# A change to a kernel

A Trainium2 kernel in raw Bass. Each change is traced through the code before it is run; then its result is given, and at the end why.

## The inputs

From the reference program:

~~~python
D_MODEL = 1024
BATCH = 1
SEQ = 1024
DEPTH = 1
GRID_W = 64
CTX_LEN = 256
HY_WIDTH = 512
HY_ORDER = 2
HY_COLS = (HY_ORDER + 1) * HY_WIDTH
S5_WIDTH = 512
S5_GROUP = 16
S5_GROUPS = S5_WIDTH // S5_GROUP
S5_STATE = 64
MIX_WIDTH = HY_WIDTH + S5_WIDTH
IN_COLS = HY_COLS + S5_WIDTH
SHORT_CONV = 3
POS_EMB_DIM = 33
FILTER_WIDTH = 64
FILTER_OUT = HY_ORDER * 2 * HY_WIDTH
DECAY_FAST = 0.3
DECAY_SLOW = 1.5
DECAY_TARGET = 1e-2
N_EXPERTS = 16
EXPERT_FF = 2816
CAPACITY_FACTOR = 2
N_MOD = 6
NORM_EPS = 1e-6
kernel_name = "hybrid_hyena_s5_ec_dit_block"
~~~

The reference program's inputs, by name, type and shape:

~~~text
x: float32 [1, 1024, 1024]
c: float32 [1, 1024]
ctx: float32 [1, 256, 1024]
c_ctx: float32 [1024]
mod_w: float32 [1, 1024, 6144]
mod_b: float32 [1, 6144]
norm1_g: float32 [1, 1024]
norm2_g: float32 [1, 1024]
w_in: float32 [1, 1024, 2048]
w_out: float32 [1, 1024, 1024]
conv_w: float32 [1, 3, 1536]
conv_b: float32 [1, 1536]
hy_w1: float32 [1, 33, 64]
hy_b1: float32 [1, 64]
hy_freq: float32 [1, 2, 64]
hy_w2: float32 [1, 64, 64]
hy_b2: float32 [1, 64]
hy_w3: float32 [1, 64, 2048]
hy_b3: float32 [1, 2048]
hy_bias: float32 [1, 2, 512]
s5_lam_re: float32 [1, 2, 32, 64]
s5_lam_im: float32 [1, 2, 32, 64]
s5_log_step: float32 [1, 2, 32]
s5_b_re: float32 [1, 2, 32, 64, 16]
s5_b_im: float32 [1, 2, 32, 64, 16]
s5_c_re: float32 [1, 2, 32, 16, 64]
s5_c_im: float32 [1, 2, 32, 16, 64]
s5_d: float32 [1, 512]
s5_glu_w: float32 [1, 512, 512]
s5_glu_b: float32 [1, 512]
router_w: float32 [1, 1024, 16]
ex_w_gate: float32 [1, 16, 1024, 2816]
ex_w_up: float32 [1, 16, 1024, 2816]
ex_w_down: float32 [1, 16, 2816, 1024]
final_g: float32 [1024]
~~~

## The kernel

This version passes the check below. Parts that the changes do not touch are left out, as marked.

~~~python
import math
from contextlib import ExitStack
import concourse.bass as bass
import numpy as np
from concourse import mybir
F32 = mybir.dt.float32
F32R = mybir.dt.float32r
I32 = mybir.dt.int32
U32 = mybir.dt.uint32
ALU = mybir.AluOpType
ACT = mybir.ActivationFunctionType
AX = mybir.AxisListType
P = 128
D = 1024
# ... lines 15 to 17 left out
KD = D // P
# ... lines 19 to 37 left out
ROWS = {"c": (0, 8), "c_ctx": (8, 8), "norm1": (16, 8), "conv": (24, 36), "conv_b": (60, 12),
        "d": (72, 4), "glu_b": (76, 4), "mod_b": (80, 16)}
# ... lines 40 to 67 left out
    tt = np.linspace(0.0, 1.0, SEQ, dtype=np.float32)[t].astype(np.float64)
# ... lines 69 to 80 left out
        self.eng, self.sem, self.n = eng, sem, 0
# ... lines 82 to 85 left out
def bcast(ap, shape):
    return ap.unsqueeze(len(shape) - 1).to_broadcast(shape)
class Core:
    def __init__(self, nc, ctx, ins, consts, out):
        self.nc, self.ctx, self.i, self.c, self.out = nc, ctx, ins, consts, out
        self.base = -(-nc.sbuf_base // 32) * 32
        self.arena = ctx.enter_context(nc.sbuf_tensor("arena", [P, 206 * 256], F32))
        self.ps = ctx.enter_context(nc.psum_tensor("psum", [P, 8, 512], F32))
        a = self.arena
        kb = 256
        def at(first, n, start=0):
            return a[:, int((start + first) * kb):int((start + first) * kb) + int(n * kb)]
        self.at = at
# ... lines 99 to 105 left out
        self.bc = at(176, 20).rearrange("p (b n) -> p b n", b=5)
        small = at(196, 8)
        self.cols = small[:, 0:NROWS]
        self.mod_cols = small[:, 96:128].rearrange("p (j w) -> p j w", w=2)
        self.ident = small[:, 128:256]
        self.ones = small[:, 256:384]
        self.rstd = small[:, 384:400]
        self.inv_col = small[:, 400:404]
        self.scale1 = small[:, 404:420].rearrange("p (w k) -> p w k", w=2)
# ... lines 115 to 120 stand in the diff
        s5p = at(204, 2)
        self.steps = s5p[:, 0:NEXP + CH]
        self.tau8, self.r8 = s5p[:, 192:224], s5p[:, 224:256]
        dram = lambda name, *shape: nc.dram_tensor(name, shape, F32).ap()
        self.s5_in, self.s5_out = dram("scratch_s5_in", 4, P, 2048), dram("scratch_s5_out", 4, P, 2048)
# ... lines 126 to 132 stand in the diff
        self.h2 = nc.dram_tensor("scratch_h2", (SEQ, D), F32).ap()
        self.moe = nc.dram_tensor("scratch_moe", (SEQ, D), F32).ap()
        self.stage_sems = []
        kept = lambda name: ctx.enter_context(nc.semaphore(name))
# ... lines 137 to 141 left out
        self.w_in_first = self.over("p_wraw0", 128, 4, F32).rearrange("p (k n) -> p k n", k=KD)
    def over(self, name, first, n, dtype=F32R):
        return self.nc.alloc_sbuf_tensor_at(name, [P, n * 256], dtype, offset=self.base + int(first * 1024))[:, :]
    def sem(self, name):
        self.stage_sems.append(self.nc.alloc_semaphore(name=name))
        return self.stage_sems[-1]
# ... lines 148 to 152 left out
def prepare(k):
    nc, ps = k.nc, k.ps
    NC = 2 * PAIRS
    QA = 4
    NU, NSLOT = 24, 3
    tt, ts, stt = nc.vector.tensor_tensor, nc.vector.tensor_scalar, nc.vector.scalar_tensor_tensor
# ... lines 159 to 175 left out
    both_high = [k.over(f"a_bothhigh{order}", at, 4) for order, at in enumerate((166.5, 88))]
    both_low = [k.over(f"a_bothlow{order}", at, 4) for order, at in enumerate((68, 84))]
    decay = k.at(92, 16).rearrange("p (j c) -> p j c", j=8)
    wbuf = k.at(108, 24).rearrange("p (s n) -> p s n", s=NSLOT)
    mod_rows = k.at(132, 4).rearrange("p (s n) -> p s n", s=2)
    silu_c = k.at(136, 1).rearrange("p (k m) -> p k m", k=KD)
# ... lines 182 to 205 left out
    wmod = k.i["mod_w"].rearrange("l (k p) n -> p (l k) n", p=P)
    loaded, ready, turned, silu, colsd, hload, hmm, hready, sine, sload, rload, spread, sturned, bturned, brawd, ctd, bbd = (
        k.sem("a_" + n) for n in ("rows", "const", "turned", "silu", "cols", "hload", "hmm", "hready", "sine", "sload", "rload", "spread",
# ... lines 209 to 211 left out
    used, ev, tr, rowput, kload, kmm, kf, absd, summed, asum, accd, amm, afree, sdr, own, pown, hybin = (
        k.sem("a_" + n) for n in ("used", "ev", "tr", "rowput", "kload", "kmm", "kf", "abs", "summed", "asum", "acc", "amm", "afree", "sd", "own", "pown", "hyb"))
    aready, adone, cn, otd, epd, bdd, str_, lmm, sev, put_out = (
        k.sem("s_" + n) for n in ("aready", "adone", "cneg", "ot", "ep", "bd", "tr", "lmm", "ev", "put_out"))
# ... lines 216 to 218 left out
    ss, mean, root = (k.sem("a_" + n) for n in ("ss", "mean", "root"))
    dmm, cp, done = (k.sem("d_" + n) for n in ("mm", "cp", "done"))
    wgot = [k.sem(f"a_w{s}") for s in range(NSLOT)]
# ... lines 222 to 227 stand in the diff
        shape = [P, QA, T, NH]
        pr, pi = bcast(pre[:, cols, e], shape), bcast(pim[:, cols, e], shape)
        cr, ci = (x[:, cols, :].unsqueeze(2).to_broadcast(shape) for x in (cre, cim))
# ... lines 231 to 240 left out
    with nc.Block() as block:
        @block.sync
        def _(sp):
            def rows_of(name, ap):
                r, n = ROWS[name]
                sp.dma_start(rows[r:r + n, :], ap).then_inc(loaded, 16)
            def unit(u):
# ... lines 248 to 267 stand in the diff
                sp.dma_start(ring[:, h % 2, 0:1536], k.c["dft_filter"][h % 4].rearrange("p m k n -> p (m k n)")).then_inc(dgot[h % 2], 16)
            def spec_out(i):
                order, g = divmod(i, 2)
# ... lines 271 to 285 left out
            rows_of("mod_b", k.i["mod_b"][:, 0:2 * D].rearrange("b (k p) -> (b k) p", p=P))
# ... lines 287 to 295 left out
            for r, name in enumerate(("s5_b_re", "s5_b_im")):
                sp.dma_start(raw[32 * r:32 * r + 32, :], k.i[name][0].rearrange("d (a w) p h -> (d a) (w p h)", w=2)).then_inc(rload, 16)
            for r, name in enumerate(("s5_c_re", "s5_c_im")):
# ... lines 299 to 336 left out
            for n, xin_slot in enumerate(k.token_slots):
                src = k.i["x"][0, (n - 2) * P:(n - 1) * P, :] if n >= 2 else k.i["ctx"][0, n * P:(n + 1) * P, :]
# ... lines 339 to 343 left out
            sp.wait_ge(rowput, 128)
        @block.gpsimd
        def _(pool):
            nc.gpsimd.memset(k.ones, 1.0).then_inc(ready, 1)
# ... lines 348 to 360 left out
            def tables(q):
# ... lines 362 to 364 left out
                for d in range(2):
                    table(nc.gpsimd, link, ot, q, d, ct[:, 0], ct[:, 1], (1, T + 1), -1, pt[:, 0:512], pt[:, 512:1024])
# ... lines 367 to 372 stand in the diff
                    pool.wait_ge(joined, 1)
                link(nc.gpsimd.tensor_tensor(sums[order], forward[order], backward[order], ALU.add))
# ... lines 375 to 380 left out
        def _(pe):
            def unit(u):
                c4, kk = divmod(u, 8)
# ... lines 384 to 391 stand in the diff
                if n >= 2:
                    pe.wait_ge(kf, n - 1)
# ... lines 394 to 403 left out
            def row_sums(order, j):
# ... lines 405 to 408 left out
                nc.tensor.matmul(ps[32 * g:32 * g + 32, 5, :], k.ones[:, 0:32], ab[j % 3][:, 0, :], start=j < 4, stop=j >= 4).then_inc(summed, 1)
# ... lines 410 to 431 left out
            def quarter(q):
                pe.wait_ge(afree, q // 2 + 1)
                pe.wait_ge(epd, q + 1)
                for i in range(4):
                    r, d = divmod(i, 2)
# ... lines 437 to 449 left out
                for i, (r, d) in enumerate(((0, 0), (1, 0), (0, 1), (1, 1))):
# ... lines 451 to 463 left out
            pe.wait_ge(silu, 1)
# ... lines 465 to 470 left out
            pe.wait_ge(spread, 1)
# ... lines 472 to 515 left out
            for b in range(4):
                last = nc.tensor.transpose(ps[:, 3, b * P:(b + 1) * P], mod_rows[:, 0, b * P:(b + 1) * P], k.ident)
# ... lines 518 to 542 left out
        def _(act):
            act.dma_start(w1, k.i["hy_w1"][0]).then_inc(hload, 16)
            act.dma_start(feats, k.c["feats_t"]).then_inc(hload, 16)
            for i, src in enumerate((k.i["hy_b1"], k.i["hy_b2"], k.i["hy_freq"][0, 0:1], k.i["hy_freq"][0, 1:2])):
# ... lines 547 to 550 left out
            nc.scalar.activation(silu_c.rearrange("p k m -> p m k")[:, 0:2, :], ps[:, 0, 0:16].rearrange("p (w k) -> p w k", w=2), ACT.Silu).then_inc(silu, 1)
# ... lines 552 to 562 left out
            def total(order):
                act.wait_ge(summed, 8 * order + 8)
                nc.scalar.activation(acc, ps[:, 5, :], ACT.Copy).then_inc(accd, 1)
            def tokens(n):
                src = k.i["x"][0, (n - 2) * P:(n - 1) * P, :] if n >= 2 else k.i["ctx"][0, n * P:(n + 1) * P, :]
                if n >= 2:
                    act.wait_ge(ss, n - 1)
                act.dma_start(xin[:, n % 2, :], src).then_inc(xgot[n % 2], 16)
            def squares(*tiles):
                for n in tiles:
                    act.wait_ge(xgot[n % 2], 16 * (n // 2 + 1))
                    nc.scalar.activation(xin[:, n % 2, :], xin[:, n % 2, :], ACT.Square, accum_out=k.rstd[:, n:n + 1]).then_inc(ss, 1)
# ... lines 575 to 577 left out
            def half_of(i):
# ... lines 579 to 581 left out
                nc.scalar.activation(half[:, (i // 3) % 2, :], ps[:, 1, :], ACT.Copy).then_inc(cp, 1)
            def quarter(q):
                for i in range(4):
                    r, d = divmod(i, 2)
# ... lines 586 to 588 left out
                    nc.scalar.activation(et[:, r, d], ps[:, 6 + i % 2, :].rearrange("p (a n) -> p a n", a=QA), ACT.Copy).then_inc(sev, 1)
# ... lines 590 to 594 left out
                nc.scalar.activation(lw, ps[:, 6, 0:LAGS], ACT.Copy).then_inc(sev, 1)
                act.wait_ge(sev, 5 * q + 5)
                act.dma_start(k.s5_local[QA * q:QA * q + QA].rearrange("a w n -> (a w) n"), lw).then_inc(put_lw, 16)
            def high_rows(order):
                act.wait_ge(joined, order + 1)
                nc.scalar.activation(both_high[order], both[order], ACT.Copy).then_inc(both_hi, 1)
# ... lines 601 to 604 left out
            act.wait_ge(spread, 1)
            act.wait_ge(sturned, 1)
            nc.scalar.activation(hid_high, hid2, ACT.Copy).then_inc(hid_hi, 1)
            act.wait_ge(bturned, 1)
            nc.scalar.activation(k.at(178.5, 4), ps[:, 2:4, :].rearrange("p b n -> p (b n)"), ACT.Copy).then_inc(brawd, 1)
# ... lines 610 to 624 left out
            nc.scalar.activation(mod_rows[:, 0, :], ps[:, 4, :], ACT.Copy).then_inc(ev, 1)
# ... lines 626 to 650 left out
        def _(dve):
# ... lines 652 to 682 left out
                    nc.vector.reciprocal(k.inv_row, ps[:, 6, :]).then_inc(afree, 1)
                else:
                    nc.vector.reciprocal(k.inv_col, ps[:, 7, 0:HQ]).then_inc(afree, 1)
# ... lines 686 to 693 stand in the diff
                dve.wait_ge(summed, 8 * (i // 12) + 8)
                tt(even_p[h % 2], ps[:, 0, :], half[:, h % 2, :], ALU.add)
                tt(even_m[h % 2], ps[:, 0, :], half[:, h % 2, :], ALU.subtract).then_inc(done, 1)
# ... lines 697 to 734 left out
            def steps0():
# ... lines 736 to 738 left out
                e = k.steps[:, 0:NEXP].unsqueeze(1).to_broadcast([P, NC, NEXP])
# ... lines 740 to 782 left out
            def modulation_columns():
                dve.wait_ge(tr, 1)
                r = ROWS["mod_b"][0]
# ... lines 786 to 794 left out
            dve.wait_ge(silu, 1)
# ... lines 796 to 800 left out
            nc.vector.tensor_copy(srows[64:96, :].rearrange("p (w n) -> p w n", w=2), bcast(steprow, [32, 2, NP])).then_inc(spread, 1)
# ... lines 802 to 875 left out
            dve.wait_ge(ss, TOK // P)
            r = k.rstd[:, 0:TOK // P]
            ts(r, r, 1.0 / D, EPS, ALU.mult, ALU.add).then_inc(mean, 1)
            dve.wait_ge(root, 1)
            nc.vector.reciprocal(r, r)
def mix(k):
    nc, ps = k.nc, k.ps
    NT, NX, NW, NZ = TOK // P, 5, 3, 3
# ... lines 884 to 888 left out
    last_unit = [max(i for i, (x, _) in enumerate(units) if x == n) for n in range(NCT)]
    ends = {i: n for n, i in enumerate(last_unit)}
# ... lines 891 to 900 left out
    h = [k.over(f"p_h{i}", at, 4, F32).rearrange("p (k t) -> p k t", k=KD) for i, at in enumerate((152, 156, 25))]
    x_high, x_low = (k.over(f"p_x{n}", 48 + 32 * i, 32).rearrange("p (k t) -> p k t", k=KD) for i, n in enumerate(("high", "low")))
# ... lines 903 to 922 left out
    wgot = [k.first_weights] + [k.sem(f"p_w{s}") for s in range(1, NW)]
    uout = [k.sem(f"p_uout{s}") for s in range(3)]
    x1o, x2o = ([k.sem(f"p_{n}out{q}") for q in range(HQ)] for n in ("x1", "x2"))
    norm, tr, ev, hhi, hlo = (k.sem("p_" + n) for n in ("norm", "tr", "ev", "hhi", "hlo"))
# ... lines 927 to 930 left out
    smm, sev, angs, angc, sins, omm, oev, scand, std = (k.sem("q_" + n) for n in ("smm", "sev", "angs", "angc", "sins", "omm", "oev", "scan", "std"))
# ... lines 932 to 937 left out
    with nc.Block() as block:
        @block.sync
        def _(sp):
# ... lines 941 to 945 left out
            def weights(n):
# ... lines 947 to 949 left out
                sp.dma_start(wraw[n % NW], w_in[:, :, c * P:(c + 1) * P]).then_inc(wgot[n % NW], 16)
# ... lines 951 to 964 left out
            def out_tables(q):
                if q:
                    sp.wait_ge(omm, q)
# ... lines 968 to 974 left out
            def chunk_inputs(q):
                if q >= 3:
                    sp.wait_ge(omm, q - 2)
# ... lines 978 to 1031 left out
        def _(pe):
            def turn_tokens(n):
                pe.wait_ge(norm, n + 1)
                if n >= 2:
                    pe.wait_ge(ev, n - 1)
# ... lines 1037 to 1062 left out
            def states(q):
                pe.wait_ge(tgot, 16 * (q + 1))
                pe.wait_ge(ugot[q % 3], 16 * T * (q // 3 + 1))
                if q == 0:
                    pe.wait_ge(ev, NT)
# ... lines 1068 to 1085 left out
            def outputs(q):
# ... lines 1087 to 1101 left out
                last.then_inc(omm, 1)
# ... lines 1103 to 1123 left out
        def _(act):
            def scaled(n):
# ... lines 1126 to 1128 left out
                nc.scalar.activation(xn[:, n % 2, :], xin[n % NX], ACT.Copy, scale=k.rstd[:, n:n + 1]).then_inc(norm, 1)
            def high_tile(n):
                act.wait_ge(ev, n + 1)
                high = c_high if n < 2 else x_high
                nc.scalar.activation(high[:, :, columns_of(n)], h[n % 3], ACT.Copy).then_inc(hhi, 1)
            def high_part(n):
                act.wait_ge(wgot[n % NW], 16 * (n // NW + 1))
                if n >= NW:
                    act.wait_ge(mm, last_unit[n - NW] + 1)
                nc.scalar.activation(whigh[n % NW], wraw[n % NW], ACT.Copy).then_inc(whi, 1)
# ... lines 1139 to 1152 left out
            def keep(m):
# ... lines 1154 to 1158 left out
                nc.scalar.activation(k.v[:, 4 * r:4 * r + 4, q * P:(q + 1) * P], ps[:, turn_bank(m), :].rearrange("p (j c) -> p j c", j=4), ACT.Copy).then_inc(vev, 1)
# ... lines 1160 to 1165 left out
            def states(q):
# ... lines 1167 to 1171 left out
                for c in range(C):
                    act.wait_ge(smm, q * C + c + 1)
                    nc.scalar.activation(bre[:, c, :], ps[:, 4 + c % 2, 0:CH], ACT.Copy)
                    nc.scalar.activation(bim[:, c, :], ps[:, 4 + c % 2, CH:2 * CH], ACT.Copy).then_inc(sev, 1)
            def outputs(q):
                if q >= 2:
                    act.wait_ge(yput[q % 2], 16 * T * (q // 2))
                act.wait_ge(omm, q + 1)
                nc.scalar.activation(ys[q % 2].rearrange("p (a w) j -> p w a j", w=2), ps[:, 6:8, 0:A * P].rearrange("p w (a j) -> p w a j", a=A), ACT.Copy).then_inc(oev, 1)
# ... lines 1181 to 1232 left out
        def _(dve):
            link = Links(dve, own)
            tt, ts = nc.vector.tensor_tensor, nc.vector.tensor_scalar
            def evacuate(n):
# ... lines 1237 to 1244 left out
                last.then_inc(ev, 1)
# ... lines 1246 to 1266 left out
            def keep(m):
                q, r = divmod(m, 2)
# ... lines 1269 to 1271 left out
                tt(x1_out[:, q % 2, 4 * r:4 * r + 4, :], ps[:, turn_bank(m), :].rearrange("p (j c) -> p j c", j=4),
                   k.inv_row[:, q * P:(q + 1) * P].unsqueeze(1).to_broadcast([P, 4, P]), ALU.mult).then_inc(vev, 1)
# ... lines 1274 to 1283 left out
            def angles(q):
# ... lines 1285 to 1287 left out
                for d in range(2):
                    cols = slice(d * PAIRS + A * q, d * PAIRS + A * q + A)
                    link(tt(sin[:, A * d:A * d + A, :], bcast(k.tau8[:, cols], [P, A, CH]), k.steps[:, NEXP:NEXP + CH].unsqueeze(1).to_broadcast([P, A, CH]), ALU.mult))
# ... lines 1291 to 1302 left out
            def turn_in(q):
# ... lines 1304 to 1307 left out
                if q >= 2:
                    dve.wait_ge(omm, q - 1)
# ... lines 1310 to 1375 left out
def long_convs(k):
    nc, ps = k.nc, k.ps
# ... lines 1378 to 1396 left out
    xgot, rgot, ygot, wgot, ggot, pre, gel = (k.sem("l_" + n) for n in ("x", "rows", "y", "w", "gw", "pre", "gelu"))
    def bank(f):
        return 4 * (f % 2)
    with nc.Block() as block:
        @block.sync
        def _(sp):
# ... lines 1403 to 1448 left out
            sp.wait_ge(mm, 8)
            inverse(2)
# ... lines 1451 to 1457 stand in the diff
            sp.dma_start(k.wo, k.i["w_out"].rearrange("l (q p) n -> p (l q) n", p=P)).then_inc(wgot, 16)
# ... lines 1459 to 1465 stand in the diff
                first = 32 * order + 8 * j
                high, low = (parts_slot[slot].rearrange("p (m k n) -> p m k n", m=4, k=4) for slot, _ in place[order, j])
                for n, mat in enumerate(mats_order):
# ... lines 1469 to 1476 left out
                for n, mat in enumerate(mats_order):
# ... lines 1478 to 1482 left out
            def backward(order, n, kks):
                par, tile = divmod(n, 4)
                o = ps[:, bank(par) + tile, :]
                e, h = divmod(tile, 2)
# ... lines 1487 to 1522 left out
        def _(act):
            def part(order, j, which, n):
# ... lines 1525 to 1528 left out
                nc.scalar.activation(parts_slot[slot][:, c], raw_slot[slot][:, c], ACT.Copy).then_inc(parts, 1)
            def high_signal(order, n):
                if order:
                    act.wait_ge(fin, n + 1)
                nc.scalar.activation(v_high[n], k.v[:, n, :], ACT.Copy).then_inc(vhi, 1)
            def evacuate(order, j):
# ... lines 1535 to 1539 left out
                nc.scalar.activation(half[:, j % 2, 0, :], ps[:, b + 1, :], ACT.Copy)
                nc.scalar.activation(half[:, j % 2, 1, :], ps[:, b + 3, :], ACT.Copy).then_inc(cp, 1)
# ... lines 1542 to 1563 left out
            act.wait_ge(wgot, 16)
            act.wait_ge(inv, 12)
            for kk in (3, 0, 1):
                nc.scalar.activation(k.w_high[kk], k.wo[:, kk, :], ACT.Copy)
        @block.vector
        def _(dve):
# ... lines 1570 to 1574 left out
            def combine(order, j):
# ... lines 1576 to 1586 left out
                kre, kim = (k.spec[:, n:4:2, f, :].unsqueeze(2).to_broadcast(shape) for n in range(2))
# ... lines 1588 to 1607 left out
            def gated(n):
                par, tile = divmod(n, 4)
# ... lines 1610 to 1633 left out
def output_and_route(k, block):
    nc, ps = k.nc, k.ps
# ... lines 1636 to 1644 left out
    free = k.small[:, 512:1024]
    rw = free[:, 0:256].rearrange("p (k e) -> p k e", k=KD)
# ... lines 1647 to 1658 left out
    mm, sig, fin, got, omm, own, xg = (k.sem("g_" + n) for n in ("mm", "sig", "fin", "got", "omm", "own", "x"))
    rgot, ss, mean, rt, hh, tr, tev, lmm, ex, exd, atr, ftr, spilled, sel_in = (
        k.sem("r_" + n) for n in ("load", "ss", "mean", "sqrt", "h2", "tr", "tev", "lmm", "ex", "exp", "atr", "ftr", "spilled", "sel"))
    put = [k.sem(f"r_put{s}") for s in range(2)]
    scaled2, index, reversed_ = (k.sem("r_" + n) for n in ("a2", "index", "reversed"))
# ... lines 1664 to 1671 stand in the diff
        sp.dma_start(rw[:, :, 0:NE], k.i["router_w"].rearrange("l (k p) e -> p (l k) e", p=P)).then_inc(rgot, 16)
        sp.wait_ge(mm, 8)
        sp.wait_ge(scaled2, 1)
        sp.dma_start(x2[:, 5:8, :], rows[:, 5:8, :]).then_inc(xg, 16)
        for m in range(8):
            sp.wait_ge(got, 2 * m + 2)
# ... lines 1678 to 1691 stand in the diff
        for q in range(4):
            nc.scalar.activation(x_high[q], k.x2t[:, q, :], ACT.Copy).then_inc(xhi, 1)
        def high_outputs(q):
            act.wait_ge(fin, 2 * q + 2)
            nc.scalar.activation(y_high[q], y5[:, q, :], ACT.Copy).then_inc(yhi, 1)
        def high_weights(q):
            act.wait_ge(fin, 2 * q + 2)
            nc.scalar.activation(w_high[4 + q], wo[:, 4 + q, :], ACT.Copy).then_inc(whi, 1)
        r = ROWS["glu_b"][0]
        for n in range(8):
            q, h = divmod(n, 2)
# ... lines 1703 to 1713 left out
        def squares(n):
            m, h = divmod(n, 2)
            act.wait_ge(got, n + 1)
            if n:
                act.wait_ge(ss, n)
            else:
                act.wait_ge(sig, 8)
            nc.scalar.activation(ps[:, 3, :], x2[:, m, 512 * h:512 * h + 512], ACT.Square, accum_out=sums[:, m, h:h + 1]).then_inc(ss, 1)
# ... lines 1722 to 1724 left out
        def turned(m):
            for h in range(2):
# ... lines 1727 to 1729 left out
                nc.scalar.activation(h2t[:, 512 * h:512 * h + 512], ps[:, h, :], ACT.Copy).then_inc(tev, 1)
        def parts(m):
# ... lines 1732 to 1734 left out
            nc.scalar.activation(part[:, m % 2, :], ps[:, 2, P * (m % 2):P * (m % 2) + P], ACT.Copy).then_inc(pev, 1)
# ... lines 1736 to 1747 left out
        nc.scalar.activation(lg, lg, ACT.Exp).then_inc(exd, 1)
        for n in range(2):
# ... lines 1750 to 1755 stand in the diff
    def _(pool):
        spare, zero = k.small[0:1, 480:481], k.small[:, 481:482].bitcast(I32)
        nc.gpsimd.memset(free[:, 0:256], 0.0).then_inc(padded, 1)
# ... lines 1759 to 1770 stand in the diff
            m, h = divmod(n, 2)
            t, f = slice(m * P, (m + 1) * P), slice(h * 512, (h + 1) * 512)
            for kk in tiles:
# ... lines 1774 to 1777 left out
                last = nc.tensor.matmul(o, xl[kk % 4][:, t], w_high[kk][:, f], start=False, stop=kk == KD - 1)
# ... lines 1779 to 1801 left out
        for n in range(8):
            q, h = divmod(n, 2)
# ... lines 1804 to 1814 left out
        pe.wait_ge(rgot, 16)
        pe.wait_ge(grouped, 1)
        for n in range(16):
            if n >= 4:
                pe.wait_ge(got, n - 3)
            products(n, range(4 if n < 4 else 0, KD)).then_inc(omm, 1)
# ... lines 1821 to 1830 left out
        summed(7)
        pe.wait_ge(ex, 2)
# ... lines 1833 to 1838 stand in the diff
            last = nc.tensor.transpose(ps[:, 7, n * NR:(n + 1) * NR], list_, k.ident[0:NR, 0:NR])
        last.then_inc(ftr, 1)
    @block.vector
    def _(dve):
        link = Links(dve, own)
        nc.vector.scalar_tensor_tensor(k.bc[:, k.A2, :], k.bc[:, k.A2, :], 1.0, norm2, ALU.add, ALU.mult).then_inc(scaled2, 1)
# ... lines 1845 to 1852 left out
        for kk, made in ((3, 0), (0, 0), (1, 0), (2, 1)):
# ... lines 1854 to 1857 left out
        for n in range(8):
            q, h = divmod(n, 2)
# ... lines 1860 to 1872 left out
        def residual(n):
            m, h = divmod(n, 2)
            dve.wait_ge(omm, n + 1)
# ... lines 1876 to 1880 left out
            link(nc.vector.tensor_tensor(t, ps[:, 4 + n % 4, :], k.bc[:, k.G1, h * 512:(h + 1) * 512], ALU.mult))
            nc.vector.tensor_tensor(x2[:, m, h * 512:(h + 1) * 512], x2[:, m, h * 512:(h + 1) * 512], t, ALU.add).then_inc(got, 1)
        def means(m):
            dve.wait_ge(ss, 2 * m + 2)
            r = k.rstd[:, m:m + 1]
            link(nc.vector.tensor_tensor(r, sums[:, m, 0:1], sums[:, m, 1:2], ALU.add))
            nc.vector.tensor_scalar(r, r, 1.0 / D, EPS, ALU.mult, ALU.add).then_inc(mean, 1)
        def scaled(m, h):
# ... lines 1889 to 1895 left out
            nc.vector.tensor_tensor(h2[:, m % 2, f], x2[:, m, f], k.bc[:, k.A2, f], ALU.mult).then_inc(s2, 1)
        def normed(m):
# ... lines 1898 to 1900 left out
            for h in range(2):
                f = slice(512 * h, 512 * h + 512)
                o = h2[:, m % 2, f]
                dve.wait_ge(s2, 2 * m + h + 1)
                nc.vector.scalar_tensor_tensor(o, o, r, k.bc[:, k.SH2, f], ALU.mult, ALU.add).then_inc(hh, 1)
# ... lines 1906 to 1949 left out
        nc.vector.tensor_copy(k.idx_now.bitcast(I32), k.idx_t[:, 0:1]).then_inc(k.weights.first_index, 1)
class Weights:
# ... lines 1952 to 1960 left out
    def __init__(self, k):
        assert self.UNITS % self.NS == 0 and self.UNITS % self.NHI == 0
        self.high = [k.over(f"w_high{s}", 16 * (self.NS + s), 16) for s in range(self.NHI)]
        self.hi_done = k.ctx.enter_context(k.nc.semaphore("e_high"))
# ... lines 1965 to 1970 stand in the diff
        self.down = [k.i["ex_w_down"][:, :, P * a:P * (a + t), :].rearrange("l e (p f) n -> l e p f n", p=P) for a, t in zip(self.first_tile, self.tiles)]
        self.down_pairs = k.i["ex_w_down"][:, :, 0:P * self.tiles[0], :].rearrange("l e (g p f) n -> l e p g f n", p=P, f=2)
    def elements(self, n):
        if n < 4:
            return 2 * 2 * self.chunks[0][1]
        return 4 * self.chunks[n // 4][1] if n < self.DOWN else self.tiles[self.down_order[n - self.DOWN]] * D
# ... lines 1977 to 2004 left out
def experts(k, block):
    nc, ps = k.nc, k.ps
    wt = k.weights
    chunks, NCW, FT, NS, NHI, UNITS, DOWN, tiles = wt.chunks, wt.NCW, wt.FT, wt.NS, wt.NHI, wt.UNITS, wt.DOWN, wt.tiles
    raw, got, elements = wt.raw, wt.got, wt.elements
    XT_AT = DOWN + 3
    low = [k.over(f"w_low{s}", 16 * s, 16) for s in range(NS)]
    high = wt.high
# ... lines 2013 to 2029 left out
    idx_next = k.small[:, 453:454].bitcast(U32)
    spare = k.small[0:1, 480:481]
    zero = k.small[:, 481:482].bitcast(I32)
    hi_done = wt.hi_done
    used, lo_done, idxr, gat, xtr, xev, silu, amul, atr, ahi, alo, yev, put, spared = (
        k.sem("e_" + n) for n in ("used", "low", "idx", "gather", "xtr", "xev", "silu", "amul", "atr", "ahi", "alo", "yev", "put", "spared"))
# ... lines 2036 to 2043 left out
    eps = k.small[:, 482:483]
    BY_DVE, BY_POOL = (0, 3, 4, 5, 6, 7), (1, 2)
    rows_in, ss, mean, rt, recip, scaled, by_dve, by_pool, stored, rows_done, rows_out, own = (
        k.sem("z_" + n) for n in ("rows_in", "ss", "mean", "sqrt", "recip", "scaled", "dve", "pool", "stored", "rows", "out", "own"))
# ... lines 2048 to 2057 left out
    def _(sp):
        def loads(e, first):
            for n in range(first, UNITS):
                sp.wait_ge(used, multiplied(e, n - NS))
                wt.load(sp, e, n)
# ... lines 2063 to 2069 left out
        for n in range(UNITS):
# ... lines 2071 to 2076 left out
            wt.load(sp, LAST, n)
# ... lines 2078 to 2082 left out
        for i, m in enumerate(BY_DVE[:2]):
# ... lines 2084 to 2087 left out
        for i, m in enumerate(BY_DVE[2:5]):
# ... lines 2089 to 2095 left out
    @block.gpsimd
    def _(pool):
        pool.sem_inc(spared, 2)
# ... lines 2099 to 2104 stand in the diff
                pool.wait_ge(idxr, 2 * e + 2)
                pool.wait_ge(xtr, 2 * e + 2)
                pool.wait_ge(spared, 2 * e + 2)
                nc.gpsimd.tensor_tensor(spare, spare, spare, ALU.add).then_inc(spared, 1)
# ... lines 2109 to 2112 left out
                nc.gpsimd.tensor_tensor(spare, spare, spare, ALU.add).then_inc(spared, 1)
# ... lines 2114 to 2121 left out
            for i, m in enumerate(BY_POOL):
                pool.wait_ge(scaled, i + 1)
                nc.gpsimd.tensor_tensor(tile[m], tile[m], k.bc[:, k.FG, :], ALU.mult).then_inc(by_pool, 1)
# ... lines 2125 to 2130 left out
    def _(pe):
# ... lines 2132 to 2147 left out
        def products(e, last_e):
            for n in range(UNITS):
# ... lines 2150 to 2153 left out
                if n < 4:
                    for kl in range(2):
                        kk = 2 * n + kl
                        x = slice(kk * P, (kk + 1) * P)
                        for b in range(3):
# ... lines 2159 to 2162 left out
                            last = nc.tensor.matmul(o, xt_l[:, x], h[:, f], start=False, stop=kk == KD - 1)
                elif n < DOWN:
                    c, up = n // 4, n % 4 // 2
                    if n % 2 == 0 and n > 4:
                        pe.wait_ge(amul if up else silu, e * NCW + c)
                    for b in range(2):
                        if n == 4 and b == 1:
                            pe.wait_ge(silu, e * NCW + 1)
                        for kl in range(4):
# ... lines 2172 to 2177 left out
                            last = nc.tensor.matmul(o, xt_l[:, x], h[:, f], start=False, stop=kk == KD - 1)
                else:
                    d = wt.down_order[n - DOWN]
# ... lines 2181 to 2183 left out
                    if n == UNITS - 1 and last_e:
                        for half in range(2):
                            for i in range(tiles[d]):
                                f = wt.first_tile[d] + i
                                a = slice(f * P, (f + 1) * P)
                                w = slice(i * D + half * 512, i * D + (half + 1) * 512)
# ... lines 2190 to 2195 left out
                    for i in range(tiles[d]):
                        f = wt.first_tile[d] + i
                        a = slice(f * P, (f + 1) * P)
                        begins, ends = n == DOWN and i == 0, n == UNITS - 1 and i == tiles[d] - 1
                        for x, m, first in ((at_h, h, True), (at_h, l, False), (at_l, h, False)):
                            for half in range(2):
                                last = nc.tensor.matmul(ps[:, 6 + half, :], x[:, a], m[:, i * D + half * 512:i * D + (half + 1) * 512],
# ... lines 2203 to 2205 left out
                    transpose_act(e, n // 4 - 1)
                if n == XT_AT and not last_e:
                    pe.wait_ge(alo, e * NCW + NCW)
# ... lines 2209 to 2214 stand in the diff
    @block.scalar
    def _(act):
        def high_part(e, n):
            act.wait_ge(got[n % NS], wt.landed(e, n))
            act.wait_ge(used, multiplied(e, n - NHI))
            w = elements(n)
            nc.scalar.activation(high[n % NHI][:, 0:w], raw[n % NS][:, 0:w], ACT.Copy).then_inc(hi_done, 1)
        def high_tokens(e):
            for h in range(2):
                act.wait_ge(xtr, 2 * e + h + 1)
                nc.scalar.activation(xt_h[:, 512 * h:512 * h + 512], ps[:, 4 + h, :], ACT.Copy).then_inc(xhi, 1)
        def square(m):
            act.wait_ge(tile_in[m], 16)
            if m:
                act.wait_ge(ss, m)
            nc.scalar.activation(squares, tile[m], ACT.Square, accum_out=k.rstd[:, m:m + 1]).then_inc(ss, 1)
        def root(first, last):
            act.wait_ge(ss, last)
            nc.scalar.activation(k.rstd[:, first:last], k.rstd[:, first:last], ACT.Sqrt, scale=1.0 / D, bias=eps).then_inc(rt, 1)
        def scale(m, n):
            act.wait_ge(recip, n)
            nc.scalar.activation(tile[m], tile[m], ACT.Copy, scale=k.rstd[:, m:m + 1]).then_inc(scaled, 1)
        def step(e, last_e):
            for n in range(UNITS):
                if last_e and n == 11:
                    act.wait_ge(eps_set, 1)
                    act.wait_ge(silu, NE * NCW)
                    nc.scalar.activation(k.rstd[:, 10:11], eps, ACT.Sqrt).then_inc(g_put, 1)
                if last_e and n == 13:
                    nc.scalar.activation(final_g, k.bc[:, k.FG, :], ACT.Copy).then_inc(g_put, 1)
# ... lines 2245 to 2253 left out
                if n == 4:
                    act.wait_ge(used, multiplied(e, 3))
                    nc.scalar.activation(tiles_of(0, sg[:, 0:768]), by_tile(0, gate(0)), ACT.Silu).then_inc(silu, 1)
# ... lines 2257 to 2260 left out
                if n % 4 == 2 and 4 < n < DOWN:
# ... lines 2262 to 2264 left out
                    nc.scalar.activation(tiles_of(c, sg[:, 0:w]), by_tile(c, gate(c)), ACT.Silu).then_inc(silu, 1)
                if n % 4 == 1 and 5 <= n <= DOWN + 1:
                    c = n // 4 - 1
                    act.wait_ge(atr, e * NCW + c + 1)
                    nc.scalar.activation(at_h[:, at_cols(c)], two(4, chunks[c][1]), ACT.Copy).then_inc(ahi, 1)
                if n == XT_AT + 1 and not last_e:
                    high_tokens(e + 1)
            if last_e:
# ... lines 2273 to 2277 left out
                for h in range(2):
                    act.wait_ge(rows_done, h + 1)
                    act.wait_ge(ss, 8 + h)
                    nc.scalar.activation(squares[:, 0:512], ye[:, 512 * h:512 * h + 512], ACT.Square, accum_out=k.rstd[:, 8 + h:9 + h]).then_inc(ss, 1)
                act.wait_ge(mean, 1)
                nc.scalar.activation(k.rstd[:, 8:9], k.rstd[:, 8:9], ACT.Sqrt, scale=1.0 / D, bias=eps).then_inc(rt, 1)
                act.wait_ge(premul, 1)
                act.wait_ge(recip, 7)
                nc.scalar.activation(ye[:, 0:512], ye[:, 0:512], ACT.Copy, scale=k.rstd[:, 8:9]).then_inc(rows_done, 1)
# ... lines 2287 to 2289 left out
    def _(dve):
# ... lines 2291 to 2308 left out
        def last_rows():
# ... lines 2310 to 2312 left out
            for h in range(2):
                dve.wait_ge(half_down, h + 1)
                link(nc.vector.scalar_tensor_tensor(ye[:, cols[h]], ps[:, 6 + h, :], k.gate_t[:, LAST:NE], k.bc[:, k.G2, cols[h]], ALU.mult, ALU.mult))
                dve.wait_ge(rows_in, 16)
                nc.vector.tensor_tensor(ye[:, cols[h]], ye[:, cols[h]], rows[:, cols[h]], ALU.add).then_inc(rows_done, 1)
            dve.wait_ge(ss, 9)
            nc.vector.tensor_tensor(ye[:, cols[0]], ye[:, cols[0]], final_g[:, cols[0]], ALU.mult).then_inc(premul, 1)
            dve.wait_ge(ss, 10)
# ... lines 2321 to 2324 left out
        def step(e, last_e):
            for n in range(UNITS):
# ... lines 2327 to 2336 left out
                if n and n % 4 == 0 and n <= DOWN:
                    c, w = n // 4 - 1, chunks[n // 4 - 1][1]
                    dve.wait_ge(silu, e * NCW + c + 1)
# ... lines 2340 to 2355 left out
                return
            dve.wait_ge(used, multiplied(e, UNITS - 1))
# ... lines 2358 to 2363 stand in the diff
        low_part(0, 1)
        experts_of(dve, step)
# ... lines 2366 to 2369 left out
def build(nc, ins, consts, out, until=99):
    with ExitStack() as ctx:
        k = Core(nc, ctx, ins, consts, out)
# ... lines 2373 to 2375 left out
        k.wo = k.at(80, 32).rearrange("p (k n) -> p k n", k=KD)
        k.x_high, k.x_low = ([k.over(f"g_x{n}{q}", at + 4 * q, 4) for q in range(4)] for n, at in (("high", 112), ("low", 32)))
        k.w_high = [k.over(f"g_whigh{kk}", at, 4) for kk, at in enumerate((128, 132, 136, 172, 0, 4, 8, 12))]
        k.w_low = [k.over(f"g_wlow{kk}", 80 + 4 * kk, 4) for kk in range(KD)]
        k.weights = Weights(k)
# ... lines 2381 to 2384 left out
_INS = ["x", "c", "ctx", "c_ctx", "mod_w", "mod_b", "norm1_g", "norm2_g", "w_in", "w_out", "conv_w", "conv_b",
# ... lines 2386 to 2388 left out
def kernel(**inputs):
# ... lines 2390 to 2402 left out
    out = nc.dram_tensor("out", (1, SEQ, D), _mybir.dt.float32, kind="ExternalOutput").ap()
# ... lines 2404 to 2406 left out
~~~

## The check

Each version is built for the chip and then run in the instruction-level simulator with its race detector on. The run must end, and the outputs must be finite and agree with the reference within bounds. A version can fail by a data race, a semaphore race, a deadlock, NaN or inf, wrong values, a read of memory that it has not written, or a refusal by the build. The simulator fills memory that was never written with NaN and refuses most reads of bytes that still belong to an earlier tile.

## Change 1, to the kernel above

~~~diff
--- before.py
+++ after.py
@@ -115,6 +115,7 @@
         self.gate_t = small[:, 420:436]
         self.idx_t = small[:, 436:452].bitcast(I32)
         self.idx_now = small[:, 452:453].bitcast(U32)
+        self.silu_kept = small[:, 485:493]
         self.inv_row = small[:, 512:1024]
         self.small = small
         self.extra = small[:, 1024:2048]
@@ -126,7 +127,7 @@
         self.s5_local = dram("scratch_s5_local", PAIRS, 32, LAGS)
         self.G1, self.A2, self.SH2, self.G2, self.FG = range(5)
         self.spec_d = dram("scratch_spec", 2, 4, P, 2048)
-        self.mod_d = dram("scratch_mod", 4, D)
+        self.mod_d = dram("scratch_mod", 3, D)
         self.x1_d, self.x2_d = dram("scratch_x1", P, 8, HY), dram("scratch_x2", P, HQ, SEQ)
         self.z_u = nc.dram_tensor("scratch_u", (S5W, T, CH), F32).ap()
         self.z_y = nc.dram_tensor("scratch_y", (S5W, T, XCH), F32).ap()
@@ -222,6 +223,7 @@
     biasin = [k.sem(f"a_bias{s}") for s in range(2)]
     dgot = [k.sem(f"d_got{s}") for s in range(2)]
     row_banks = (6, 0)
+    width = lambda c4: 256 if c4 == 2 else 512
     def table(eng, link, out, q, d, cre, cim, first, sign, s0, s1):
         cols = slice(d * PAIRS + QA * q, d * PAIRS + QA * q + QA)
         e = slice(first[d], first[d] + T)
@@ -248,20 +250,23 @@
                 c4, kk = divmod(u, 8)
                 if u >= NSLOT:
                     sp.wait_ge(used, u - NSLOT + 1)
-                sp.dma_start(wbuf[:, u % NSLOT], wmod[:, kk, c4 * 2 * D:(c4 + 1) * 2 * D]).then_inc(wgot[u % NSLOT], 16)
+                n = width(c4)
+                sp.dma_start(wbuf[:, u % NSLOT, 0:4 * n], wmod[:, kk, c4 * 2 * D:c4 * 2 * D + 4 * n]).then_inc(wgot[u % NSLOT], 16)
             def bias(c4):
                 if c4 == 1:
                     sp.wait_ge(ready, 9)
                 else:
                     sp.wait_ge(tr, 1)
+                w = width(c4)
                 for g in range(4):
-                    n = c4 * 2 * D + g * 512
-                    sp.dma_start(mod_rows[32 * g:32 * g + 1, c4 % 2, :], k.i["mod_b"][0:1, n:n + 512]).then_inc(biasin[c4 % 2], 16)
+                    n = c4 * 2 * D + g * w
+                    sp.dma_start(mod_rows[32 * g:32 * g + 1, c4 % 2, 0:w], k.i["mod_b"][0:1, n:n + w]).then_inc(biasin[c4 % 2], 16)
             def row_out(c4):
                 sp.wait_ge(ev, c4 + 1)
+                w = width(c4)
                 for g in range(4):
-                    r, h = divmod(4 * (c4 - 1) + g, 2)
-                    sp.dma_start(k.mod_d[r:r + 1, h * 512:h * 512 + 512], mod_rows[32 * g:32 * g + 1, c4 % 2, :]).then_inc(rowput, 16)
+                    r, n = divmod(2 * D * (c4 - 1) + g * w, D)
+                    sp.dma_start(k.mod_d[r:r + 1, n:n + w], mod_rows[32 * g:32 * g + 1, c4 % 2, 0:w]).then_inc(rowput, 16)
             def dft(h):
                 if h >= 2:
                     sp.wait_ge(dmm, 3 * (h - 2) + 3)
@@ -367,6 +372,8 @@
                 nc.gpsimd.memset(pt[:, 0:1], 0.0).then_inc(otd, 1)
                 pool.wait_ge(otd, q + 1)
                 pool.dma_start(k.s5_out[q], ot.rearrange("p r d a n -> p (r d a n)")).then_inc(put_out, 16)
+            pool.wait_ge(silu, 1)
+            nc.gpsimd.tensor_copy(k.silu_kept, silu_c[:, :, 0])
             pool.wait_ge(w3got, 32)
             for order in range(2):
                 if order:
@@ -384,8 +391,9 @@
                 pe.wait_ge(wgot[u % NSLOT], 16 * (u // NSLOT + 1))
                 if kk == 0 and c4:
                     pe.wait_ge(ev, c4)
+                n = width(c4)
                 for g in range(4):
-                    last = nc.tensor.matmul(ps[32 * g:32 * g + 32, 4, :], silu_c[:, kk, :], wbuf[:, u % NSLOT, g * 512:(g + 1) * 512], start=kk == 0, stop=kk == KD - 1)
+                    last = nc.tensor.matmul(ps[32 * g:32 * g + 32, 4, 0:n], silu_c[:, kk, :], wbuf[:, u % NSLOT, g * n:(g + 1) * n], start=kk == 0, stop=kk == KD - 1)
                 last.then_inc(used, 1)
             def kernel_rows(order, j):
                 n = 8 * order + j
@@ -686,8 +694,8 @@
             def mod_row(c4):
                 dve.wait_ge(used, 8 * c4 + 8)
                 dve.wait_ge(biasin[c4 % 2], 64)
-                r = mod_rows[:, c4 % 2, :]
-                tt(r, ps[:, 4, :], r, ALU.add).then_inc(ev, 1)
+                r = mod_rows[:, c4 % 2, 0:width(c4)]
+                tt(r, ps[:, 4, 0:width(c4)], r, ALU.add).then_inc(ev, 1)
             def even(i):
                 h = i // 3
                 dve.wait_ge(cp, h + 1)
@@ -1451,7 +1459,7 @@
             inverse(3)
             for q in range(4):
                 sp.dma_start(ul[:, q, :].rearrange("p (t j) -> p t j", t=T), k.z_u[q * P:(q + 1) * P, :, CCH:CH]).then_inc(ygot, 16)
-            for n, row in enumerate((k.G1, k.SH2, k.A2, k.G2)):
+            for n, row in enumerate((k.G1, k.SH2, k.A2)):
                 sp.dma_start(k.bc[:, row, :], k.mod_d[n:n + 1, :].to_broadcast([P, D])).then_inc(rgot, 16)
             sp.dma_start(k.bc[:, k.FG, :], k.i["final_g"].rearrange("(a n) -> a n", a=1).to_broadcast([P, D])).then_inc(rgot, 16)
             sp.wait_ge(done, 8)
@@ -1459,7 +1467,7 @@
             sp.dma_start(k.gw, k.i["s5_glu_w"].rearrange("l (q p) n -> p (l q) n", p=P)).then_inc(ggot, 16)
             sp.dma_start(norm2, k.i["norm2_g"].to_broadcast([P, D])).then_inc(rgot, 16)
             sp.wait_ge(ggot, 16)
-            sp.wait_ge(rgot, 96)
+            sp.wait_ge(rgot, 80)
         @block.tensor
         def _(pe):
             def forward(order, j):
@@ -1664,8 +1672,15 @@
     padded, grouped, pev, zmm = (k.sem("r_" + n) for n in ("padded", "grouped", "part", "zmm"))
     s2 = k.sem("r_scaled")
     norm2 = k.at(168, 4)
+    gate_cols = [k.at(at, 4) for at in (140, 148, 152, 156, 160, 164, 168, 28)]
+    behind_tile = {0: 0, 2: 1, 3: 2, 4: 3, 5: 4, 6: 5, 7: 6}
+    silu_wide = k.at(12, 4).rearrange("p (k m) -> p k m", k=KD)
+    gate_bias = k.at(44, 4)[0:1, :]
+    gate_in, spread, gmm = (k.sem("r_" + n) for n in ("gatein", "spread", "gmm"))
     @block.sync
     def _(sp):
+        def gate_load(kk):
+            sp.dma_start(gate_cols[kk], k.i["mod_w"].rearrange("l (k p) n -> p (l k) n", p=P)[:, kk, 5 * D:6 * D]).then_inc(gate_in, 16)
         rows = k.i["x"].rearrange("b (m p) n -> p (b m) n", p=P)
         sp.dma_start(x2[:, 0:5, :], rows[:, 0:5, :]).then_inc(xg, 16)
         sp.wait_ge(padded, 1)
@@ -1678,14 +1693,22 @@
             sp.dma_start(k.moe[m * P:(m + 1) * P, :], x2[:, m, :]).then_inc(spilled, 16)
             sp.wait_ge(hh, 2 * m + 2)
             sp.dma_start(k.h2[m * P:(m + 1) * P, :], h2[:, m % 2, :]).then_inc(put[m % 2], 16)
+            if m - 1 in behind_tile:
+                sp.wait_ge(spilled, 16 * m)
+                sp.wait_ge(s2, 2 * m)
+                sp.wait_ge(ss, 2 * m)
+                gate_load(behind_tile[m - 1])
         for n in range(3):
             k.weights.load(sp, 0, n)
         for s in range(2):
             sp.wait_ge(put[s], 64)
         sp.wait_ge(tr, 16)
+        sp.wait_ge(spilled, 128)
+        gate_load(behind_tile[7])
+        gate_load(7)
+        sp.dma_start(gate_bias, k.i["mod_b"][0:1, 5 * D:6 * D]).then_inc(gate_in, 16)
         for n in range(3, k.weights.NS):
             k.weights.load(sp, 0, n)
-        sp.wait_ge(spilled, 128)
     @block.scalar
     def _(act):
         nc.scalar.activation(w_high[2], wo[:, 2, :], ACT.Copy).then_inc(whi, 1)
@@ -1750,6 +1773,8 @@
             act.wait_ge(k.weights.got[n], 32)
             w = k.weights.elements(n)
             nc.scalar.activation(k.weights.high[n][:, 0:w], k.weights.raw[n][:, 0:w], ACT.Copy).then_inc(k.weights.hi_done, 1)
+        act.wait_ge(gmm, 1)
+        nc.scalar.activation(k.bc[:, k.G2, :], ps[:, 0:2, :].rearrange("p b n -> p (b n)"), ACT.Copy).then_inc(k.gate_row, 1)
         act.wait_ge(ex, 3)
         nc.scalar.activation(vrev, vals[:, ::-1], ACT.Copy).then_inc(reversed_, 1)
     @block.gpsimd
@@ -1759,12 +1784,14 @@
         nc.gpsimd.memset(spare, 0.0).then_inc(index, 1)
         nc.gpsimd.memset(zero, 0).then_inc(index, 1)
         pool.wait_ge(index, 2)
+        pool.wait_ge(omm, 16)
+        nc.gpsimd.tensor_copy(silu_wide, k.silu_kept.unsqueeze(2).to_broadcast([P, KD, P])).then_inc(spread, 1)
         for s in range(2):
             pool.wait_ge(put[s], 64)
         pool.wait_ge(spilled, 128)
         pool.wait_ge(ex, 5)
         pool.indirect_dma_start(k.at(144, 4), None, k.h2, bass.IndirectOffsetOnAxis(ap=k.idx_t[:, 0:1].bitcast(U32), axis=0)).then_inc(k.weights.first_gather, 16)
-        pool.sem_inc(k.weights.gather_issued, 1)
+        nc.gpsimd.tensor_tensor(spare, spare, spare, ALU.add).then_inc(k.weights.gather_issued, 1)
     @block.tensor
     def _(pe):
         def products(n, tiles):
@@ -1833,6 +1860,14 @@
         for m in range(4):
             last = nc.tensor.transpose(ps[0:NR, 5, m * P:(m + 1) * P], lg[:, 2 * m:2 * m + 2, :].rearrange("p h e -> p (h e)"), k.ident)
         last.then_inc(atr, 1)
+        pe.wait_ge(gate_in, 16 * 9)
+        pe.wait_ge(spread, 1)
+        for kk in range(KD):
+            for h in range(2):
+                nc.tensor.matmul(ps[:, h, :], silu_wide[:, kk, :], gate_cols[kk][:, 512 * h:512 * h + 512], start=kk == 0, stop=False)
+        for h in range(2):
+            last = nc.tensor.matmul(ps[:, h, :], k.ones[0:1, :], gate_bias[:, 512 * h:512 * h + 512], start=False, stop=True)
+        last.then_inc(gmm, 1)
         pe.wait_ge(ex, 4)
         pe.wait_ge(reversed_, 1)
         for n, list_ in enumerate((vals, vrev, idf, irev)):
@@ -1965,6 +2000,7 @@
         self.first_index = k.ctx.enter_context(k.nc.semaphore("e_first_index"))
         self.gather_issued = k.ctx.enter_context(k.nc.semaphore("e_gather_issued"))
         self.first_gather = k.ctx.enter_context(k.nc.semaphore("e_first_gather"))
+        k.gate_row = k.ctx.enter_context(k.nc.semaphore("e_gate_row"))
         self.raw = [k.over(f"w_raw{s}", 16 * s, 16, F32) for s in range(self.NS)]
         self.got = [k.ctx.enter_context(k.nc.semaphore(f"e_got{s}")) for s in range(self.NS)]
         self.gate_up = [k.i[n].rearrange("l e (k p) f -> l e p k f", p=P) for n in ("ex_w_gate", "ex_w_up")]
@@ -2099,6 +2135,7 @@
         pool.sem_inc(idxr, 1)
         nc.gpsimd.memset(eps, EPS).then_inc(eps_set, 1)
         pool.wait_ge(wt.first_index, 1)
+        pool.wait_ge(wt.gather_issued, 1)
         def tokens(e, last):
             if not last:
                 nc.gpsimd.tensor_tensor(idx_next.bitcast(I32), k.idx_t[:, bass.ds(e + 1, 1)], zero, ALU.add).then_inc(idxr, 1)
@@ -2209,6 +2246,7 @@
                     pe.wait_ge(gat, e * 16 + 16)
                     transpose_tokens()
         pe.sem_inc(used, NS)
+        pe.wait_ge(k.gate_row, 1)
         pe.wait_ge(wt.first_gather, 16)
         transpose_tokens()
         experts_of(pe, products)
@@ -2358,6 +2396,7 @@
             dve.wait_ge(idxr, 2 * e + 1)
             nc.vector.scalar_tensor_tensor(ye, ps[:, 6:8, :].rearrange("p b n -> p (b n)"), k.gate_t[:, which(e)], k.bc[:, k.G2, :], ALU.mult, ALU.mult).then_inc(yev, 1)
         dve.sem_inc(yev, 1)
+        dve.wait_ge(k.gate_row, 1)
         dve.wait_ge(wt.gather_issued, 1)
         low_part(0, 0)
         low_tokens(0)
~~~

### Trace

**Step 1. Hunks in order.**
- Core: adds `silu_kept = small[:, 485:493]`.
- `mod_d` shrinks from 4 rows to 3.
- prepare: `width` is 256 for c4 == 2, else 512.
- SP `unit`, `bias`, `row_out`: narrower third chunk; `wbuf`, `mod_rows`, `biasin`, `rowput`.
- Pool: copies `silu_c[:, :, 0]` to `silu_kept` after `silu`.
- PE `unit` and DVE `mod_row`: bank 4, columns 0:n.
- long_convs: three `bc` row loads instead of four; `rgot` 96 becomes 80.
- output_and_route: names `gate_cols`, `behind_tile`, `silu_wide`, `gate_bias`; semaphores `gate_in`, `spread`, `gmm`.
- SP there: six gate loads inside the tile loop, two more and the bias after it; the `spilled` 128 wait moves up.
- ACT: copies banks 0 and 1 to `bc` row G2, increments `gate_row`.
- Pool: `silu_wide` broadcast; `gather_issued` now rides on an add on `spare`.
- PE: 16 matmuls plus 2 bias matmuls into banks 0 and 1.
- Weights and experts: `gate_row` created; waits added on PE and DVE, and a `gather_issued` wait on Pool.

**Step 2. Narrow third chunk.** For c4 = 1, `divmod(g * 512, 1024)` gives rows 0, 0, 1, 1 at columns 0, 512, 0, 512. For c4 = 2, 2048 + 256g gives row 2 at 0, 256, 512, 768. The weight columns are 4096 to 5119, exactly A2. There are still eight `row_out` DMAs, so `sp.wait_ge(rowput, 128)` is met. PE slices `g * 256` of the 1024 elements loaded, and DVE reads the 256 columns PE wrote. Values agree.

**Step 3. Row count in long_convs.** Three rows, `final_g` and `norm2` make five DMAs, which is 80. The order G1, SH2, A2 matches rows 0, 1, 2. Partial `rgot` waits, if any, are in left-out lines.

**Step 4. `silu_kept`.** Who writes it before the read? Pool does, after `silu` reaches 1, and only ACT's Silu increments that. Column 0 is c, the first of the two rows in `ROWS`. The visible neighbours in `small` are 480, 481, 482 and 512 onward, so 485:493 is disjoint from them. Whether something else reuses `at(136, 1)` in prepare is in left-out lines. The read is in a later block, and the reader is the same engine on the same partitions.

**Step 5. Places of the new operands.** `w_high[7]` is at 12, where `silu_wide` goes; Pool waits `omm` 16, so all products have read it. Units 0 to 3 hold `2 * 2 * self.chunks[0][1]` elements; with 768, as `sg[:, 0:768]` suggests, that is 12 KiB of each 16 KiB slot. Bytes 12 to 16, 28 to 32 and 44 to 48 are therefore free of the first loads. `x_low[3]` at 44 is read by products only, and SP passes `got` 16 before `gate_bias`. A later 16 KiB unit in slot 0 must wait for PE's `used`, which follows the gate matmuls in PE order.

**Step 6. Matmul legality and banks.** Operands are plain F32 in SBUF, outputs are 512 columns, one bank each. Each bank starts at kk == 0 and stops with the bias row, over one partition at partition 0 for both operands. Banks 0 and 1 were drained by `turned`, through `tev`; PE's waits on it are in left-out lines, but PE stands behind `ex` 2 by then. After the ACT read, `pe.wait_ge(k.gate_row, 1)` keeps the experts' matmuls off those banks.

**Step 7. Deadlock?** `gate_in` needs 9 × 16 = 144. In the loop, m − 1 takes 0, 2, 3, 4, 5, 6: six loads. Then `behind_tile[7]`, 7 and the bias: nine. SP's waits there (`put`, `tr`, `spilled`) do not depend on `gmm`. Pool's `spread` depends on `omm`. ACT waits `gmm` before `reversed_`, and PE issues the gate matmuls before it waits for `reversed_`. No cycle.

**Step 8. Gate loads over x2 tiles.** `behind_tile` with 140, 148, ..., 168 places gate columns where x2 tile j lies at 140 + 4j; the layout of x2 is left out, but `norm2` at 168 with SP's `scaled2` wait before `x2[:, 5:8]` fits it. Each load must follow the spill of that tile, since the spill DMA reads it. Does the wait prove this? Trip m = 0 issues
`sp.dma_start(k.moe[m * P:(m + 1) * P, :], x2[:, m, :]).then_inc(spilled, 16)`
for tile 0; there is no gate load. Trip m = 1 waits `got` 4, issues the spill of tile 1, waits `hh` 4, issues the h2 store, and only then does
`sp.wait_ge(spilled, 16 * m)`, that is 16.
At that point two spills have been issued, with 32 increments possible. The Trainium skill's DMA page says a DMA's increments come from engines that finish independently, that completion is not FIFO per issuing engine, and that when two in flight share a semaphore the lower threshold can be filled by the later one. So 16 can be met by tile 1's spill, or by a mix of both, while tile 0 is still being read.

**Step 9. Does another wait cover it?** `s2` ≥ 2 and `ss` ≥ 2 are compute reads of tile 0, not its spill. `hh` concerns h2, and `put` is waited on only for stores of h2. Nothing printed between the two spills waits on `spilled`. Trip m = 4: five spills issued, the wait is for 64 out of 80. Trip m = 7: eight issued, the wait is for 112 out of 128. Each of the six loads has the flaw; m = 2 has no load, since 1 is not in `behind_tile`. The old code waited on `spilled` only for the full 128, and kept `put` in two semaphores by parity, as it did with `xgot`, `dgot` and `biasin`. The two loads after the loop follow the full 128 and are sound.

**Step 10. Remaining places.** `gather_issued` on the add on `spare`: Pool waits for it in experts before the next use of `spare`. Row G2 is written by ACT, and DVE waits `gate_row` 1 before its first `ye`. The first gather targets 144, which no gate load uses.

**Step 11. Weighing.** Arithmetic, counts, banks and the G2 hand-over hold. The one fault is `sp.wait_ge(spilled, 16 * m)` with m + 1 spills issued: different increments can meet it, first at m = 1. The forecast is a semaphore race; the remaining doubt is whether the detector takes DMAs of one queue as completing in order.

Verdict before the run: it fails with a semaphore race (chance of passing: 25 in 100).

### Result

The version failed with a semaphore race.

~~~text
SemaphoreRace: SP (I-5893) waits for semaphore $146 r_spilled >= 16, which can be met by SP (I-5884) (incremented it to 16) and also by SP (I-5888) (incremented it to 32): on hardware the wait may pass after either.
~~~

## Trying a fix

Step 8 found this fault: the wait for `r_spilled` >= 16 is the one of trip m = 1, the increment to 16 is tile 0's spill and the one to 32 is tile 1's. The wait has to stand before the next spill is issued, so that only earlier spills can meet it.

~~~diff
--- before.py
+++ after.py
@@ -1691,9 +1691,10 @@
         for m in range(8):
             sp.wait_ge(got, 2 * m + 2)
+            if m - 1 in behind_tile:
+                sp.wait_ge(spilled, 16 * m)
             sp.dma_start(k.moe[m * P:(m + 1) * P, :], x2[:, m, :]).then_inc(spilled, 16)
             sp.wait_ge(hh, 2 * m + 2)
             sp.dma_start(k.h2[m * P:(m + 1) * P, :], h2[:, m % 2, :]).then_inc(put[m % 2], 16)
             if m - 1 in behind_tile:
-                sp.wait_ge(spilled, 16 * m)
                 sp.wait_ge(s2, 2 * m)
                 sp.wait_ge(ss, 2 * m)
~~~

At each moved wait exactly m spills are issued, so 16 * m is their full sum, also at m = 3 after the trip without a wait. The spill of tile m comes after the wait. No count changes, and no wait depends on later work of SP, so no deadlock arises. What remains is a hidden fault in left-out lines: a partial `rgot` wait, or a later writer over `silu_c` that does not wait for Pool. Chance of passing: 77 in 100.

The patched version passed the check.

The pass confirms that the moved wait closes the race, and neither doubt about left-out lines (`rgot`, `silu_c`) showed a fault; the patched version was not run on a chip. The patch cures the fault and gives up the overlap of spills on six trips. "The wait has to stand before the next spill" is too strong: a later wait for `16 * (m + 1)`, or a semaphore per tile, would also serve.

## Why change 1 failed

For a wait for at least a count, an increment left out of that count is safe when it is ordered after the wait or after the counted increments. The next tile's spill was neither: it was issued before the wait, and the Trainium skill's page "DMA: Bandwidth & Descriptors" says that completion is not FIFO per issuing engine. Before the change, the printed lines waited on `spilled` only for 128, the total of its eight spills.

On a chip the skill page supports the same early pass, since engines finish independently.

The trace in hindsight. The forecast was right, by the true cause, and steps 8 and 9 decided it. Step 5 writes "Bytes 12 to 16, 28 to 32 and 44 to 48" where its own 16 KiB slots make these KiB, and it inferred the chunk width 768 from `sg[:, 0:768]`. Steps 3, 4, 6 and 8 rested partly on left-out lines (the `rgot` waits, reuse of `silu_c`, PE's waits on `tev`, the layout of `x2`) and said so. The result settles the doubt in step 11 for this wait: the detector does not take the increments of these two spills, DMAs of one queue, as ordered. The patched version's pass agrees with what steps 2 to 7 and 10 conclude, though it tests none of them alone.

To carry over. At a wait for at least a count on a DMA semaphore, look at each increment that the count leaves out: it must be ordered after the wait or after the increments that are counted. Where one engine issues all the DMAs on the semaphore, each raising it by 16, nothing orders them among themselves and that engine itself waits, the threshold must equal 16 times the number issued before the wait.
